# A change to a kernel

A Trainium2 kernel in Tile. Each change is traced through the code before it is run; then its result is given, and at the end why.

## The inputs

From the reference program:

~~~python
D_MODEL = 1024
BATCH = 1
SEQ = 256
DEPTH = 1
N_META = 16
DN_HEADS = 4
DN_HEAD_DIM = 128
DN_WIDTH = DN_HEADS * DN_HEAD_DIM
DN_CONV = 4
DN_CHUNK = 64
SB_HEADS = 8
SB_HEAD_DIM = 64
SB_WIDTH = SB_HEADS * SB_HEAD_DIM
SB_BLOCK = 128
N_BRANCH = 2
IN_COLS = 4 * DN_WIDTH + 2 * DN_HEADS + 3 * SB_WIDTH + N_BRANCH * D_MODEL
SPLIT_POINTS = [3 * DN_WIDTH, 4 * DN_WIDTH, 4 * DN_WIDTH + DN_HEADS, 4 * DN_WIDTH + 2 * DN_HEADS,
                4 * DN_WIDTH + 2 * DN_HEADS + 3 * SB_WIDTH]
COL_DN_V0 = 2 * DN_WIDTH
COL_SB_V0 = 4 * DN_WIDTH + 2 * DN_HEADS + 2 * SB_WIDTH
N_GROUPS = 4
EXPERTS_PER_GROUP = 8
TOP_K_IN_GROUP = 2
EXPERT_FF = 256
DEEPNORM_ALPHA = (2.0 * DEPTH) ** 0.25
DEEPNORM_BETA = (8.0 * DEPTH) ** -0.25
LN_EPS = 1e-5
RMS_EPS = 1e-6
kernel_name = "hybrid_gdn_stickbreak_hiermoe_block"
~~~

The reference program's inputs, by name, type and shape:

~~~text
x: float32 [1, 256, 1024]
meta_tokens: float32 [16, 1024]
ln_emb_g: float32 [1024]
ln_emb_b: float32 [1024]
w_in: float32 [1, 1024, 5640]
b_gate: float32 [1, 2, 1024]
dn_conv_w: float32 [1, 4, 1536]
dn_a_log: float32 [1, 4]
dn_dt_bias: float32 [1, 4]
dn_norm_g: float32 [1, 128]
w_branch_dn: float32 [1, 512, 1024]
w_branch_sb: float32 [1, 512, 1024]
w_out: float32 [1, 1024, 1024]
ln1_g: float32 [1, 1024]
ln1_b: float32 [1, 1024]
router_group_w: float32 [1, 1024, 4]
router_group_b: float32 [1, 4]
router_expert_w: float32 [1, 4, 1024, 8]
router_expert_b: float32 [1, 4, 8]
expert_w_gate: float32 [1, 4, 8, 1024, 256]
expert_w_up: float32 [1, 4, 8, 1024, 256]
expert_w_down: float32 [1, 4, 8, 256, 1024]
ln2_g: float32 [1, 1024]
ln2_b: float32 [1, 1024]
~~~

## The kernel

This version passes the check below. Parts that the changes do not touch are left out, as marked.

~~~python
from contextlib import ExitStack
import concourse.bass as bass
import concourse.tile as tile
from concourse import mybir
from concourse._compat import with_exitstack
F32 = mybir.dt.float32
F32R = mybir.dt.float32r
BF16 = mybir.dt.bfloat16
I32 = mybir.dt.int32
U32 = mybir.dt.uint32
AF = mybir.ActivationFunctionType
ALU = mybir.AluOpType
AX = mybir.AxisListType
PSUM = bass.MemoryType.PSUM
P = 128
D = 1024
KT = 8
NM = 16
NT = 256
L = NM + NT
HD = 4
HS = 8
NG = 4
EG = 8
NE = NG * EG
FF = 256
CAP = 64
QC = 32
NSLOT = 2 * NT
GU_EX, DN_EX = 4, 3
# ... lines 31 to 37 stand in the diff
POOL_ADD = ()
RT_AT = 2
XR_AT = (0, 6)
NW2 = 13
LN_EPS = 1e-5
RMS_EPS = 1e-6
ALPHA = 2.0 ** 0.25
NEG = -1.0e30
def f32(ap):
    return ap.bitcast(F32)
def bc(ap, shape):
    return ap.broadcast_to(shape)
def weave(fill, *chains):
    done = [0.0] * len(chains)
    live = [True] * len(chains)
    for _ in fill:
        for i, (g, n) in enumerate(chains):
            done[i] += n
            while live[i] and done[i] >= 1.0:
                done[i] -= 1.0
                live[i] = next(g, "end") != "end"
def drain(g):
    for _ in g:
        pass
@with_exitstack
def block_kernel(ctx: ExitStack, tc: tile.TileContext, io, out, dbg=None):
    nc = tc.nc
    V, A, G, T, S = nc.vector, nc.scalar, nc.gpsimd, nc.tensor, nc.sync
    ctx.enter_context(tc.manual_schedule(engines={mybir.EngineType.Pool}))
    A.preload_act_table_set("silu_and_others")
    const = ctx.enter_context(tc.tile_pool(name="const", bufs=1))
    psp_cm = tc.tile_pool(name="psp", bufs=1, space=PSUM)
    psp = psp_cm.__enter__()
    PB = {"acc": 2, "gd": 3, "sb": 3}
    def ps(tag, name):
        return psp.tile([P, 512], F32, tag=tag, bufs=PB[tag], name=name)
    def v4(t):
        return t.rearrange("p (h t) -> p h t", h=HD)
    late_cm = tc.tile_pool(name="late", bufs=1)
    lt = ctx.enter_context(late_cm)
    rg = ctx.enter_context(tc.tile_pool(name="rg", bufs=1, reuse_waits="tile"))
    br_cm = tc.tile_pool(name="br", bufs=1)
    br = br_cm.__enter__()
    ht_cm = tc.tile_pool(name="ht", bufs=1)
    ht = ht_cm.__enter__()
    pools = {"hx": ctx.enter_context(tc.tile_pool(name="hx", bufs=1, side="right", reuse_waits="tile"))}
    glp = ctx.enter_context(tc.tile_pool(name="glp", bufs=1, side="right", reuse_waits="tile"))
    x0_cm = tc.tile_pool(name="x0", bufs=1)
    x0 = x0_cm.__enter__()
    hx = pools["hx"].tile([P, 2048], F32, name="h1", tag="rd", bufs=1).rearrange("p (t d) -> p t d", t=2)
    xt = [hx[:, t, :] for t in range(2)]
    xm = x0.tile([NM, D], F32, name="xm")
    rows = x0.tile([P, P], F32, name="rows")
    S.dma_start(xm, io["meta_tokens"])
    S.dma_start(xt[0], io["x"][:P, :])
    A.dma_start(rows[0:8, :], io["ln_emb_g"].rearrange("(r p) -> r p", p=P))
    S.dma_start(xt[1], io["x"][P:, :])
    A.dma_start(rows[8:16, :], io["ln_emb_b"].rearrange("(r p) -> r p", p=P))
    A.dma_start(rows[16:64, :], io["dn_conv_w"].rearrange("j (r p) -> (j r) p", p=P))
    A.dma_start(rows[64:80, :], io["b_gate"].rearrange("j (r p) -> (j r) p", p=P))
    A.dma_start(rows[80:81, :], io["dn_norm_g"].rearrange("(r p) -> r p", p=P))
# ... lines 99 to 105 left out
    wba = ht.tile([P, KT, 8], F32, name="wba")
    alog = ht.tile([P, HD], F32, name="alog")
    dtb = ht.tile([P, HD], F32, name="dtb")
# ... lines 109 to 149 left out
    for i in range(5):
        T.matmul(ps("acc", f"warm{i}"), warm[:, :P], warm, start=True, stop=True)
    xstat = {}
    for i, xa, n in ((2, xm, NM), (0, xt[0], P), (1, xt[1], P)):
        xstat[i] = norm_stats(xa, n, f"e{i}")
    for i, xa, n in ((2, xm, NM), (0, xt[0], P), (1, xt[1], P)):
        mv, r = xstat[i]
        V.tensor_scalar(xa[:n], xa[:n], mv[:n, 0:1], r[:n], op0=ALU.subtract, op1=ALU.mult)
    ptr = ps("gd", "ptr")
    T.transpose(ptr[:, :NROW], rows[:NROW, :], ident[:NROW, :NROW])
    cols = ht.tile([P, NROW], F32, name="cols")
    A.copy(cols, ptr[:, :NROW])
    gcol = lambda k: cols[:, k:k + 1]
    bcol = lambda k: cols[:, 8 + k:9 + k]
    ccol = lambda j, r: cols[:, 16 + 12 * j + r:17 + 12 * j + r]
    bgcol = lambda r: cols[:, 64 + r:65 + r]
    ngcol = cols[:, 80:81]
    hTh = ht.tile([P, KT, L], F32R, name="hTh")
    hTl = ht.tile([P, KT, L], F32R, name="hTl")
    for k in range(KT):
        pt = ps("gd" if k % 2 else "sb", f"pt{k}")
        for xa, n, c0 in ((xt[0], P, NM), (xm, NM, 0), (xt[1], P, NM + P)):
            T.transpose(pt[:, c0:c0 + n], xa[:n, k * P:(k + 1) * P], ident[:n, :n])
        hf = x0.tile([P, L], F32, name=f"hf{k}", tag="hf", bufs=3)
        if k % 4:
            A.activation(hf, pt[:, :L], AF.Identity, bias=bcol(k), scale=gcol(k))
            V.tensor_copy(hTh[:, k, :], hf)
        else:
            V.tensor_scalar(hf, pt[:, :L], gcol(k), bcol(k), op0=ALU.mult, op1=ALU.add)
            A.copy(hTh[:, k, :], hf)
        V.tensor_sub(hTl[:, k, :], hf, f32(hTh[:, k, :]))
    x0_cm.__exit__(None, None, None)
    gs_cm = tc.tile_pool(name="gs", bufs=1, reuse_waits="tile")
    mx = gs_cm.__enter__()
    wring = []
    def load_split(src, name, pool=None, bufs=WB, sub=None):
        a, b = src.shape[1:]
        wring.append(name)
        raw = lt.tile([P, 1024], F32, name=f"wr_{name}", tag=f"wr{len(wring) % WR}").rearrange("p (a b) -> p a b", a=a)
        both = (pool or rg).tile([P, 2048], F32R, name=f"ws_{name}", tag="rd", bufs=bufs)
        wh, wl = (both[:, i * 1024:(i + 1) * 1024].rearrange("p (a b) -> p a b", a=a) for i in range(2))
        S.dma_start(raw, src)
        A.copy(wh, raw)
        (sub or V).tensor_sub(wl, raw, f32(wh))
        return wh, wl
    def mm3(pt, lh, ll, rh, rl, first, last):
        T.matmul(pt, lh, rh, start=first, stop=False)
        T.matmul(pt, lh, rl, start=False, stop=False)
        T.matmul(pt, ll, rh, start=False, stop=last)
    w_in = io["w_in"].rearrange("(k p) c -> p k c", p=P)
    todo, split = [], []
    def columns(c0, n, n0, use):
        todo.extend((c0 + j * P, n0, use, j) for j in range(n // P))
    def project(n):
        for _ in range(n):
            i = project.i
            while len(split) < min(i + WB, len(todo)):
                c = todo[len(split)][0]
                split.append(load_split(w_in[:, :, c:c + P], f"in{c}", sub=V if len(split) in DVE_SUB else G))
            c, n0, use, j = todo[i]
            wh, wl = split[i]
# ... lines 211 to 222 stand in the diff
    idb = const.tile([P, P], BF16, name="idb")
    ltb = const.tile([P, P], BF16, name="ltb")
    negu = ht.tile([P, P], BF16, name="negu")
    negm = ht.tile([P, P], BF16, name="negm")
    off = {b: ht.tile([P, P], F32, name=f"off{b}") for b in (4, 8, 16, 32, 64, 128)}
    n2 = ht.tile([P, P], F32, name="n2")
    def masks():
        G.memset(hsel, 1.0)
        G.affine_select(hsel, hsel, pattern=[[-16, HD]], compare_op=ALU.is_ge, fill=0.0, base=0, channel_multiplier=1)
        G.affine_select(hsel, hsel, pattern=[[16, HD]], compare_op=ALU.is_ge, fill=0.0, base=15, channel_multiplier=-1)
        yield
        G.tensor_sub(lt_, le, ident)
        G.tensor_copy(ltb, lt_)
        G.tensor_sub(ltm, lem, ident[:64, :64])
        yield
        G.tensor_copy(idb, ident)
        G.tensor_scalar(negu, gt, NEG, None, op0=ALU.mult)
        yield
        G.tensor_scalar(negm, gt, 1.0, -NEG, op0=ALU.subtract, op1=ALU.mult)
        yield
        for b, m in off.items():
            v, o = (t.rearrange("p (r c j) -> p r c j", c=2, j=b // 2) for t in (m, ones))
            G.affine_select(v, o, pattern=[[b, P // b], [256, 2], [0, b // 2]], compare_op=ALU.is_ge, fill=0.0, base=b // 2 - 1 - 256, channel_multiplier=-1)
            if b < P:
                G.affine_select(v, v, pattern=[[-b, P // b], [0, 2], [0, b // 2]], compare_op=ALU.is_ge, fill=0.0, base=0, channel_multiplier=1)
            yield
        G.memset(n2, -1.0)
        same(n2, 2, P)
        G.affine_select(n2, n2, pattern=[[-1, P]], compare_op=ALU.not_equal, fill=1.0, base=0, channel_multiplier=1)
        yield
    qkv = mx.tile([P, 12, L], F32, name="qkv")
    qT = lambda h: qkv[:, h, :]
    kT = lambda h: qkv[:, 4 + h, :]
    vT = lambda h: qkv[:, 8 + h, :]
    def conv_use(r):
        def use(pt, j):
            y = qkv[:, r + j, :]
            A.activation(y, pt[:, :L], AF.Identity, scale=ccol(3, r + j))
            for s in (1, 2, 3):
                V.scalar_tensor_tensor(y[:, s:], pt[:, :L - s], ccol(3 - s, r + j), y[:, s:], op0=ALU.mult, op1=ALU.add)
            A.activation(y, y, AF.Silu)
        return use
    zT = mx.tile([P, 4, NT], F32, name="zT")
    def z_use(pt, j):
        A.activation(zT[:, j, :], pt[:, NM:L], AF.Sigmoid)
        V.scalar_tensor_tensor(zT[:, j, :], pt[:, NM:L], ngcol, zT[:, j, :], op0=ALU.mult, op1=ALU.mult)
    odT = [br.tile([P, HD, NT], F32R, name=f"od{n}") for n in "hl"]
    sqT = mx.tile([P, 4, NT], F32, name="sqT")
    skT = mx.tile([P, 4, L], F32, name="skT")
    sv = [mx.tile([P, 512], F32, name=f"sv{i}") for i in range(2)]
    svm = [mx.tile([64, 512], F32, name=f"svm{i}") for i in range(2)]
    for t in svm:
        V.memset(t, 0.0)
    osT = [br.tile([P, 4, NT], F32R, name=f"os{n}") for n in "hl"]
    N0, N1 = NM + P, NM + 2 * P
    wms = [mx.tile([P, 64], F32, name=f"wm{i}") for i in range(4)]
    for w in wms:
        V.memset(w, 0.0)
    def sq_use(pt, j):
        A.copy(sqT[:, j, :], pt[:, NM:L])
    def sk_use(pt, j):
        A.copy(skT[:, j, :], pt[:, :L])
    def sv_use(pt, j):
        t = mx.tile([P, L], F32, name=f"svT{j}", tag="svT", bufs=2)
        A.copy(t, pt[:, :L])
        svt.append(t)
    svt = []
    def sv_turn():
        for j in range(4):
            while len(svt) <= j:
                yield
            yield
            t, pt2 = svt[j], ps("sb", f"psv{j}")
            for i, (n, c0) in enumerate(((P, NM), (P, NM + P), (NM, 0))):
                T.transpose(pt2[:n, i * P:(i + 1) * P], t[:, c0:c0 + n], ident)
            cs = slice(j * P, (j + 1) * P)
            for i in range(2):
                A.copy(sv[i][:, cs], pt2[:, i * P:(i + 1) * P])
                A.copy(svm[i][32 * i:32 * i + NM, cs], pt2[:NM, 2 * P:3 * P])
            yield
    gate = br.tile([P, 16, NT], F32, name="gate")
    def gate_use(pt, j):
        A.activation(gate[:, j, :], pt[:, NM:L], AF.Sigmoid, bias=bgcol(j))
    columns(512, 512, 0, conv_use(4))
    columns(2056, 512, NM, sq_use)
    columns(2568, 512, 0, sk_use)
    columns(0, 512, 0, conv_use(0))
    columns(1024, 512, 0, conv_use(8))
    columns(3080, 512, 0, sv_use)
# ... lines 312 to 339 stand in the diff
        T.transpose(pbt[:64, 16:24], baT[:, :64], ident[:8, :8])
        pb2 = pbt[:, :16].rearrange("p (c e) -> p c e", c=2)
        V.tensor_copy(bb[:, :8].rearrange("p (c h) -> p c h", c=2), pb2[:, :, :4])
        V.tensor_add(aa[:, :8].rearrange("p (c h) -> p c h", c=2), pb2[:, :, 4:], bc(dtb[:, None, :], [P, 2, HD]))
        V.tensor_copy(jm[:, 0, :], pbt[:64, 16:20])
        V.tensor_add(jm[:, 1, :], pbt[:64, 20:24], dtb[:64])
        V.tensor_mul(jm, jm, bc(hsel[:, None, :], [64, 2, HD]))
        V.tensor_reduce(bb[:64, 8:9], jm[:, 0, :], axis=AX.X, op=ALU.add)
        V.tensor_reduce(aa[:64, 8:9], jm[:, 1, :], axis=AX.X, op=ALU.add)
    gg = mx.tile([P, 9], F32, name="gg")
    beta = mx.tile([P, 9], F32, name="beta")
    dec = mx.tile([P, 3, 8], F32, name="dec")
    decm = mx.tile([64, 1], F32, name="decm")
    nedec = mx.tile([P, 8], F32, name="nedec")
    edec = lambda c: dec[:, 0, 4 * c:4 * c + 4]
# ... lines 355 to 363 stand in the diff
        V.tensor_copy(xin[:, 2, :8].rearrange("p (c h) -> p c h", c=2), bc(alog[:, None, :], [P, 2, HD]))
        V.memset(xin[64:, 2, 8:9], 0.0)
        je = mx.tile([64, HD], F32, name="je")
        V.tensor_mul(je, alog[:64], hsel)
        V.tensor_reduce(xin[:64, 2, 8:9], je, axis=AX.X, op=ALU.add)
        A.activation(xin, xin, AF.Exp)
        u, eal = xin[:, 1, :], xin[:, 2, :]
        V.tensor_scalar_add(beta, xin[:, 0, :], 1.0)
        V.reciprocal(beta, beta)
        zz = mx.tile([P, 9], F32, name="zz")
        V.tensor_scalar_add(zz, u, 2.0)
        V.reciprocal(zz, zz)
        V.tensor_mul(zz, zz, u)
        z2 = mx.tile([P, 9], F32, name="z2")
        V.tensor_mul(z2, zz, zz)
        poly = mx.tile([P, 9], F32, name="poly")
        V.tensor_scalar_mul(poly, z2, 1.0 / 17.0)
        for d in (15, 13, 11, 9, 7, 5, 3):
            V.scalar_tensor_tensor(poly, poly, 1.0 / d, z2, op0=ALU.add, op1=ALU.mult)
        V.scalar_tensor_tensor(poly, poly, 1.0, zz, op0=ALU.add, op1=ALU.mult)
        V.tensor_scalar_mul(poly, poly, 2.0)
        V.scalar_tensor_tensor(poly, aa, 0.0, poly, op0=ALU.max, op1=ALU.add)
        V.scalar_tensor_tensor(gg, poly, -1.0, eal, op0=ALU.mult, op1=ALU.mult)
        for _ in range(9):
            yield
        pdc = ps("gd", "pdc")
        T.matmul(pdc[:, 0:8], le, gg[:, :8], start=True, stop=True)
        T.matmul(pdc[:, 8:16], gt, gg[:, :8], start=True, stop=True)
        T.matmul(pdc[:, 16:24], ones, gg[:, :8], start=True, stop=True)
        T.matmul(pdc[:64, 24:25], gtm, gg[:64, 8:9], start=True, stop=True)
        A.activation(dec.rearrange("p a b -> p (a b)"), pdc[:, :24], AF.Exp)
        A.activation(decm, pdc[:64, 24:25], AF.Exp)
        V.tensor_scalar_mul(nedec, dec[:, 0, :], -1.0)
        yield
    def invert(n, nh, mtf, name, box, tag):
        bufs = 1 if n == 64 else 2
        def pst(nm):
            return ps(tag, f"{nm}{name}")[:n, :nh * n].rearrange("p (h t) -> p h t", h=nh)
        def level(b):
            mb = mx.tile([n, nh, n], F32R, name=f"mb{b}{name}", tag=f"mb{n}", bufs=2 * bufs)
            G.tensor_tensor(mb, mtf, bc(off[b][:n, None, :n], [n, nh, n]), op=ALU.mult)
            return mb
        pT = mx.tile([n, nh, n], F32R, name=f"pT{name}", tag=f"pT{n}", bufs=bufs)
        pN = mx.tile([n, nh, n], F32R, name=f"pN{name}", tag=f"pN{n}", bufs=bufs)
        V.tensor_mul(pT, mtf, bc(n2[:n, None, :n], [n, nh, n]))
        mb = level(4)
        yield
# ... lines 411 to 414 left out
        A.copy(pN, p0)
        yield
        b, top = 4, 16 if n == 64 else P
        while b <= top:
# ... lines 419 to 423 left out
            A.copy(xo, px)
# ... lines 425 to 440 left out
        V.tensor_sub(xo, bc(ident[:n, None, :n], [n, nh, n]), pe_)
# ... lines 442 to 447 left out
        box.append(tT)
# ... lines 449 to 451 left out
        return mx.tile([P, P], F32, name="junk", tag="junk", bufs=2)
    def meta(box):
        kTm = mx.tile([P, 64], F32, name="kTm")
        vTm = mx.tile([P, 64], F32, name="vTm")
        V.tensor_copy(kTm.rearrange("p (h t) -> p h t", h=HD), qkv[:, 4:8, :NM])
        yield
        pk = ps("sb", "pkm")
# ... lines 459 to 464 left out
        sm = mx.tile([64, 1], F32, name="sm")
        V.reciprocal(sm, ssm)
        V.tensor_mul(sm, sm, beta[:64, 8:9])
        vscm = mx.tile([64, P], F32, name="vscm")
        coefm = mx.tile([64, 1], F32, name="coefm")
        V.tensor_mul(coefm, sm, decm)
        coef4 = mx.tile([64, HD], F32, name="coef4")
        V.tensor_scalar(coef4, hsel, coefm, None, op0=ALU.mult)
        kdm = mx.tile([64, HD, P], F32, name="kdm")
        for h in range(HD):
            A.activation(kdm[:, h, :], pk[:64, :P], AF.Copy, scale=coef4[:, h:h + 1])
        yield
        am = mx.tile([64, 64], F32, name="am")
        V.tensor_scalar(am, gtm, gg[:64, 8:9], None, op0=ALU.mult)
        yield
        pd = ps("sb", "pdm")
        T.matmul(pd[:64, :64], am, lem, start=True, stop=True)
        T.matmul(pd[:64, 64:128], kTm, kTm, start=True, stop=True)
        em = mx.tile([64, 64], F32, name="em")
        A.activation(em, pd[:64, :64], AF.Exp)
        V.tensor_mul(em, em, ltm)
        mtfm = mx.tile([64, 1, 64], F32, name="mtfm")
        V.scalar_tensor_tensor(mtfm[:, 0, :], pd[:64, 64:128], sm, em, op0=ALU.mult, op1=ALU.mult)
        V.tensor_add(mtfm[:, 0, :], mtfm[:, 0, :], ident[:64, :64])
        yield
        inv = []
        yield from invert(64, 1, mtfm, "m", inv, "sb")
        while not v_there:
            yield "idle"
        V.tensor_copy(vTm.rearrange("p (h t) -> p h t", h=HD), qkv[:, 8:12, :NM])
        yield
        pv = ps("sb", "pvm")
        T.transpose(pv[:64, P:2 * P], vTm, ident)
        A.activation(vscm, pv[:64, P:2 * P], AF.Copy, scale=vsm)
        yield
        T.matmul(pv[:64, :P], inv[0][:, 0, :], vscm, start=True, stop=True)
        vpm = mx.tile([64, P], F32, name="vpm")
        A.copy(vpm, pv[:64, :P])
        yield
        pS = ps("sb", "pSm")
        for h in range(HD):
            T.matmul(pS[:, h * P:(h + 1) * P], kdm[:, h, :], vpm, start=True, stop=True)
        St = mx.tile([P, HD, P], F32, name="St0", tag="St", bufs=2)
        A.copy(St.rearrange("p h t -> p (h t)"), pS)
        box.append(St)
        yield
# ... lines 511 to 517 stand in the diff
        pD = v4(ps(tag, f"pD{c}"))
        for h in range(HD):
            T.matmul(pD[:, h, :], Aall[:, h, :], le, start=True, stop=False)
# ... lines 521 to 527 stand in the diff
        for h in range(HD):
            T.transpose(pk[:, h, :], kT(h)[:, tok], ident)
        ssk = mx.tile([P, HD], F32, name=f"ssk{c}")
        for h in range(HD):
            A.activation(junk(), pk[:, h, :], AF.Square, accum_out=ssk[:, h:h + 1])
        kd = None
        if c == 0:
            kd = mx.tile([P, HD, P], F32, name=f"kd{c}")
            V.tensor_mul(kd, pk, bc(esuf(c)[:, :, None], [P, HD, P]))
        V.tensor_scalar_add(ssk, ssk, RMS_EPS)
        s = mx.tile([P, HD], F32, name=f"s{c}")
        V.reciprocal(s, ssk[:, :HD])
        V.tensor_mul(s, s, beta[:, 4 * c:4 * c + 4])
        vs = mx.tile([P, HD], F32, name=f"vs{c}")
        G.tensor_tensor(vs, ssk[:, :HD], half[:, :HD], op=ALU.pow)
        yield
        pG = v4(ps(tag, f"pG{c}"))
        for h in range(HD):
            T.matmul(pG[:, h, :], kT(h)[:, tok], kT(h)[:, tok], start=True, stop=True)
        mtf = mx.tile([P, HD, P], F32, name=f"mtf{c}", tag="mtf", bufs=2)
        for h in range(HD):
            V.scalar_tensor_tensor(mtf[:, h, :], pG[:, h, :], s[:, h:h + 1], Es[:, h, :], op0=ALU.mult, op1=ALU.mult)
        V.tensor_add(mtf, mtf, bc(ident[:, None, :], [P, HD, P]))
        yield
        inv = []
        yield from invert(P, HD, mtf, f"c{c}", inv, tag)
        while not v_there:
            yield "idle"
        pq = v4(ps(tag, f"pq{c}"))
        for h in range(HD):
            T.transpose(pq[:, h, :], qT(h)[:, tok], ident)
        rq = mx.tile([P, HD], F32, name=f"rq{c}")
        for h in range(HD):
            A.activation(junk(), pq[:, h, :], AF.Square, accum_out=rq[:, h:h + 1])
        V.tensor_scalar(rq, rq, RMS_EPS, float(P), op0=ALU.add, op1=ALU.mult)
        G.tensor_tensor(rq, rq, mhalf, op=ALU.pow)
        yield
        pv = v4(ps(tag, f"pv{c}"))
        for h in range(HD):
            T.transpose(pv[:, h, :], vT(h)[:, tok], ident)
        vsc = mx.tile([P, HD, P], F32, name=f"vsc{c}", tag="vsc", bufs=2)
        V.tensor_mul(vsc, pv, bc(vs[:, :, None], [P, HD, P]))
        yield
        pQ = v4(ps(tag, f"pQ{c}"))
        for h in range(HD):
            T.matmul(pQ[:, h, :], kT(h)[:, tok], qT(h)[:, tok], start=True, stop=True)
        V.tensor_mul(E, pQ, E)
        box.append((kd, rq, s, inv[0], vsc, E))
        yield
    def scan_state(c, st, box):
        kd, rq, s, tT, vsc, QL = box[0]
        St = st[-1]
        tok = slice(NM + c * P, NM + (c + 1) * P)
        pkS = v4(ps("gd", f"pkS{c}"))
        for h in range(HD):
            T.matmul(pkS[:, h, :], kT(h)[:, tok], St[:, h, :], start=True, stop=True)
        for h in range(HD):
            V.scalar_tensor_tensor(vsc[:, h, :], pkS[:, h, :], nedec[:, 4 * c + h:4 * c + h + 1], vsc[:, h, :], op0=ALU.mult, op1=ALU.add)
        yield
        yield
        pvp = v4(ps("gd", f"pvp{c}"))
        for h in range(HD):
            T.matmul(pvp[:, h, :], tT[:, h, :], vsc[:, h, :], start=True, stop=True)
        vt = mx.tile([P, HD, P], F32, name=f"vt{c}", tag="vt", bufs=1)
        V.tensor_mul(vt, pvp, bc(s[:, :, None], [P, HD, P]))
        yield
# ... lines 594 to 600 stand in the diff
            pS = v4(ps("gd", f"pS{c}"))
            for h in range(HD):
                T.matmul(pS[:, h, :], kd[:, h, :], vt[:, h, :], start=True, stop=True)
            Sn = mx.tile([P, HD, P], F32, name=f"St{c + 1}", tag="St", bufs=2)
            for h in range(HD):
                V.scalar_tensor_tensor(Sn[:, h, :], St[:, h, :], etot(c)[:, h:h + 1], pS[:, h, :], op0=ALU.mult, op1=ALU.add)
            st.append(Sn)
        yield
        pqv = v4(ps("gd", f"pqv{c}"))
        for h in range(HD):
            T.matmul(pqv[:, h, :], QL[:, h, :], vt[:, h, :], start=True, stop=True)
        V.tensor_add(o, o, pqv)
        sso = mx.tile([P, HD], F32, name=f"sso{c}")
        for h in range(HD):
            A.activation(junk(), o[:, h, :], AF.Square, accum_out=sso[:, h:h + 1])
        V.tensor_mul(sso, sso, rq)
        V.tensor_mul(sso, sso, rq)
        V.tensor_scalar(sso, sso, 1.0 / P, RMS_EPS, op0=ALU.mult, op1=ALU.add)
        G.tensor_tensor(sso, sso, mhalf, op=ALU.pow)
# ... lines 620 to 632 stand in the diff
        if dbg and "odT" in dbg:
            S.dma_start(dbg["odT"][:, :, c * P:(c + 1) * P], of)
        yield
    def turns(*chains):
        live = list(chains)
        while live:
            for g in list(live):
                if next(g, "end") == "end":
                    live.remove(g)
                else:
                    yield
    def delta_net():
        st, boxes = [], ([], [])
        yield from gating()
# ... lines 647 to 652 stand in the diff
            pz = [ps("sb", f"pz{2 * j + e}") for e in range(2)]
            for c, (c0, n) in enumerate(((0, N0), (N0, N1))):
                for e, r in enumerate(half_):
                    T.matmul(pz[e][:, c0:c0 + n], sqT[r, j, c * P:(c + 1) * P], skT[r, j, :n], start=True, stop=False)
                for e in range(2):
                    T.matmul(pz[e][:, c0 + n - P:c0 + n], idb, negm, start=False, stop=True)
            for e in range(2):
                h = 2 * j + e
                sg = mx.tile([P, N0 + N1], F32, name=f"sg{h}", tag="sg", bufs=4)
                kp = mx.tile([P, N0 + N1], F32, name=f"kp{h}", tag="kp", bufs=2)
                A.activation(kp, pz[e][:, :N0 + N1], AF.Sigmoid, scale=-0.125)
                A.activation(sg, pz[e][:, :N0 + N1], AF.Sigmoid, scale=0.125)
                for c0, n in ((0, N0), (N0, N1)):
                    k_ = kp[:, c0:c0 + n][:, ::-1]
                    V.tensor_tensor_scan(k_, k_, bc(one1, [P, n]), 1.0, op0=ALU.mult, op1=ALU.mult)
                    V.tensor_mul(sg[:, c0 + NM:c0 + n - 1], sg[:, c0 + NM:c0 + n - 1], kp[:, c0 + NM + 1:c0 + n])
                wm = wms[h % 4]
                two = lambda t, o: t[:, o:o + 2 * N0].rearrange("p (c n) -> p c n", c=2)[:, :, :NM]
                V.tensor_mul(wm.rearrange("p (c n) -> p c n", c=2)[:, :, :NM], two(sg, 0), two(kp, 1))
                sgs[h] = sg, wm
        def turned(j):
            out = []
            for h in (2 * j, 2 * j + 1):
                sg, wm = sgs.pop(h)
                pw = ps("sb", f"pw{h}")
                for i, c0 in enumerate((NM, N0 + NM, N0 + NM + P)):
                    T.transpose(pw[:, i * P:(i + 1) * P], sg[:, c0:c0 + P], ident)
                T.transpose(pw[:64, 3 * P:4 * P], wm, ident)
                wT = mx.tile([P, 3, P], F32, name=f"wT{h}", tag="wT", bufs=2)
                A.copy(wT.rearrange("p a b -> p (a b)"), pw[:, :3 * P])
                wTm = mx.tile([64, P], F32, name=f"wTm{h}", tag="wTm", bufs=2)
                V.tensor_copy(wTm, pw[:64, 3 * P:4 * P])
                out.append((wT, wTm))
            return out
        def values(j, ws_):
            po = ps("sb", f"po{j}")
            for i in range(4):
                for e, (wT, wTm) in enumerate(ws_):
                    o, hc = po[half_[e]], slice(64 * (2 * j + e), 64 * (2 * j + e) + 64)
                    if i == 0:
                        T.matmul(o[:, :NT], sv[0][:, hc], wT[:, :2, :].rearrange("p a b -> p (a b)"), start=True, stop=False)
                    elif i == 1:
                        T.matmul(o[:, P:NT], sv[1][:, hc], wT[:, 2, :], start=False, stop=False)
                    else:
                        c = i - 2
                        T.matmul(o[:, c * P:(c + 1) * P], svm[c][:, hc], wTm, start=False, stop=c == 1)
            osf = mx.tile([P, NT], F32, name=f"osf{j}", tag="osf", bufs=2)
            A.copy(osf, po[:, :NT])
            A.copy(osT[0][:, j, :], osf)
            V.tensor_sub(osT[1][:, j, :], osf, f32(osT[0][:, j, :]))
            if dbg and "osT" in dbg:
                S.dma_start(dbg["osT"][:, j, :], osf)
        scores(0)
        yield
        for j in range(4):
            if j + 1 < 4:
                scores(j + 1)
                yield
            ws_ = turned(j)
            yield
            values(j, ws_)
            yield
    def parameter_rows():
        for _ in range(32):
            yield
        G.memset(f32(RB), 0.0)
        G.memset(self_, 0.0)
        G.memset(lnr, 0.0)
        G.memset(asc, 1.0)
        for i in (0, 32):
            G.affine_select(self_, self_, pattern=[[-1, 24]], compare_op=ALU.not_equal, fill=1.0, base=-i, channel_multiplier=1)
        for i, v in ((40, ALPHA), (32, 1.0), (8, ALPHA)):
            G.affine_select(asc, asc, pattern=[[0, 1]], compare_op=ALU.is_ge, fill=v, base=-i, channel_multiplier=1)
        for i, nm in enumerate(("ln1_g", "ln1_b", "ln2_g", "ln2_b", "ln_emb_g", "ln_emb_b")):
            for r in (0, 32):
                S.dma_start(lnr[r + 4 * i:r + 4 * i + 4, :], io[nm].rearrange("(n c) -> n c", n=4))
        V.tensor_scalar(lnr, lnr, asc, None, op0=ALU.mult)
        A.copy(sel, self_)
        A.copy(RB[:24], lnr[:24])
        A.copy(lnh[32:], lnr[32:])
        V.tensor_sub(RB[32:], lnr[32:], f32(lnh[32:]))
    def row(pt, i, n, start, stop):
        for q in range(2):
            c = 4 * i + 2 * n + q
# ... lines 737 to 744 stand in the diff
    wr = glp.tile([P, 512], F32, name="wr", tag="gl", bufs=1)[:, :KT * (NG + NE)].rearrange("p (k c) -> p k c", k=KT)
    S.dma_start(wr[:, :, :NG], io["router_group_w"].rearrange("(k p) c -> p k c", p=P))
    for g in range(NG):
        S.dma_start(wr[:, :, NG + g * EG:NG + (g + 1) * EG], io["router_expert_w"][g].rearrange("(k p) e -> p k e", p=P))
    weave(project(20), (svc, 1.0), (dn, R3), (sbr, R4), (parameter_rows(), 1.0))
    drain(dn)
    drain(sbr)
    pe_cm.__exit__(None, None, None)
    gs_cm.__exit__(None, None, None)
    ht_cm.__exit__(None, None, None)
    ex_cm = tc.tile_pool(name="ex", bufs=1, side="right", reuse_waits="tile")
    ex = ctx.enter_context(ex_cm)
    raw = {}
    pools["ex"], pools["rg"] = ex, rg
    gu_order = ["ex"] * GU_EX + ["ee"] * GU_EE + ["mp"] * GU_MP
    dn_order = ["ex"] * DN_EX + ["rg"] * WB + ["hx"]
    taken = {"gu": 0, "rd": 0}
    def unit(tag, name):
        order = gu_order if tag == "gu" else dn_order
        k = order[taken[tag] % len(order)]
        taken[tag] += 1
        return pools[k].tile([P, 4096 if tag == "gu" else 2048], F32, name=name, tag=tag, bufs=order.count(k))
    def load_gu(*es):
        for e in es:
            if e < NE:
                raw[e] = [unit("gu", f"gu{e}").rearrange("p (a k f) -> p a k f", a=2, k=KT), None]
                for a_, nm in enumerate(("expert_w_gate", "expert_w_up")):
                    S.dma_start(raw[e][0][:, a_], io[nm][e].rearrange("(p k) f -> p k f", k=KT))
    def load_dn(*es):
        for e in es:
            if e < NE:
                raw[e][1] = unit("rd", f"dn{e}").rearrange("p (r d) -> p r d", r=2)
                S.dma_start(raw[e][1], io["expert_w_down"][e].rearrange("(p r) d -> p r d", r=2))
    keep = ctx.enter_context(tc.tile_pool(name="keep", bufs=1, side="right"))
    tl_cm = tc.tile_pool(name="tl", bufs=1, side="right", reuse_waits="tile")
    tl = tl_cm.__enter__()
    mgT = [tl.tile([P, KT, NT], F32R, name=f"mg{n}") for n in "hl"]
    stream, ahead = [], []
    for f in range(0, KT, 2):
        for nm in ("w_branch_dn", "w_branch_sb"):
            stream.append((io[nm][:, f * P:(f + 2) * P].rearrange("(k p) c -> p k c", p=P), f"{nm}{f}"))
    for n in range(2):
        for k in range(0, KT, 2):
            stream.append((io["w_out"][k * P:(k + 2) * P, n * 512:(n + 1) * 512].rearrange("(k p) c -> p k c", p=P), f"o{n}{k}"))
    def weights(i):
        while len(ahead) < min(i + WB, 13):
            src, name = stream[len(ahead)]
            ahead.append(load_split(src, name, sub=G if len(ahead) in POOL_SUB else V))
        return ahead[i]
    ln1r = tl.tile([2 * KT, P], F32, name="ln1r")
    S.dma_start(ln1r[:KT, :], io["ln1_g"].rearrange("(r p) -> r p", p=P))
    S.dma_start(ln1r[KT:, :], io["ln1_b"].rearrange("(r p) -> r p", p=P))
# ... lines 797 to 801 left out
    def router():
        S.dma_start(bias[:, :NG], io["router_group_b"].partition_broadcast(P))
        S.dma_start(bias[:, NG:], io["router_expert_b"].partition_broadcast(P))
        S.dma_start(g1, io["ln1_g"].rearrange("(p k) -> p k", k=KT))
        S.dma_start(b1, io["ln1_b"].rearrange("(p k) -> p k", k=KT))
        plc = ps("gd", "plc")
        T.transpose(plc[:, :2 * KT], ln1r, ident[:2 * KT, :2 * KT])
        ln1c = tl.tile([P, 2 * KT], F32, name="ln1c")
        A.copy(ln1c, plc[:, :2 * KT])
        for i, (o, c) in enumerate(((wrb, KT), (wr, 0))):
            G.tensor_tensor(o, wr, bc(ln1c[:, c:c + KT][:, :, None], [P, KT, NG + NE]), op=ALU.mult)
            V.tensor_reduce(wrk[:, i, :], o.rearrange("p k c -> p c k"), axis=AX.X, op=ALU.add)
        pws = ps("gd", "pws")[:, :2 * (NG + NE)].rearrange("p (i c) -> p i c", i=2)
        T.matmul(pws, bc(one1, [P, P]), wrk, start=True, stop=True)
        V.tensor_add(bias, bias, pws[:, 0, :])
        V.tensor_copy(wsum, pws[:, 1, :])
    def residual(n):
        for i, op in ((4, ALU.mult), (5, ALU.add)):
            pt = ps("gd", f"pem{i}{n}")
            row(pt, i, n, True, True)
            gb = tl.tile([P, 512], F32, name=f"gb{i}{n}", tag="gbr", bufs=2)
            A.copy(gb, pt)
# ... lines 824 to 826 left out
    for f in range(0, KT, 2):
        ws = [(weights(f), odT), (weights(f + 1), osT)]
        for j in range(2):
            cs = slice(j * P, (j + 1) * P)
            pts = []
            for b, ((wh, wl), o_) in enumerate(ws):
                pt = ps("acc" if b else "sb", f"pbr{f + j}_{b}")
                for k in range(4):
                    mm3(pt[:, :NT], wh[:, k, cs], wl[:, k, cs], o_[0][:, k, :], o_[1][:, k, :], k == 0, k == 3)
                pts.append(pt)
# ... lines 837 to 841 left out
            A.copy(mgT[0][:, f + j, :], t0)
# ... lines 843 to 851 left out
    wo = wo_cm.__enter__()
# ... lines 853 to 858 left out
    def logits_half(t, n):
        pt = ps("sb", f"h1T{t}{n}")
# ... lines 861 to 863 left out
        A.copy(h1T, pt.rearrange("p (k t) -> p k t", k=4))
# ... lines 865 to 867 left out
    def logits(t, pool):
# ... lines 869 to 872 left out
        V.tensor_scalar(nmr, nmu, r, None, op0=ALU.mult)
# ... lines 874 to 876 left out
        A.activation(h1[t], h1[t], AF.Identity, bias=nmr, scale=r)
        for l_, n in ((xnh, "h"), (xnl, "l")):
            l_.append(pool.tile([P, 1024], F32R, name=f"xn{n}{t}", tag=f"xn{t}{n}").rearrange("p (k q) -> p k q", k=KT))
        A.dma_start(spill[t * P:(t + 1) * P, :], h1[t])
        A.copy(xnh[t], hv[t])
# ... lines 882 to 896 left out
    def route(t):
# ... lines 898 to 901 left out
        d3 = bc(desc[:, None, :], [P, NG, EG])
        x3 = lambda m: bc(m[:, :, None], [P, NG, EG])
# ... lines 904 to 906 left out
        V.tensor_reduce(b, a, axis=AX.X, op=ALU.max)
        V.tensor_scalar(og, a, b, None, op0=ALU.is_equal)
        x, ms = el, []
        for i in range(2):
# ... lines 911 to 917 left out
            ms.append(m)
# ... lines 919 to 922 left out
        gaps.append((ms, og))
        if t == 0:
            gap(0)
    plgs = [ps("gd", f"plg{t}")[:, :NG + NE] for t in range(2)]
    for n in range(2):
        pts = [ps("acc", f"pw{n}_{t}") for t in range(2)]
# ... lines 929 to 934 left out
        for t, i in steps:
            wh, wl = ws[i] if n else weights(8 + i)
            ts_ = slice(t * P, (t + 1) * P)
            for k in range(2):
                kk = 2 * i + k
                mm3(pts[t], mgT[0][:, kk, ts_], mgT[1][:, kk, ts_], wh[:, k, :], wl[:, k, :], kk == 0, kk == KT - 1)
# ... lines 941 to 967 left out
    ms = tc.manual_schedule(engines={mybir.EngineType.PE, mybir.EngineType.Activation, mybir.EngineType.DVE})
    ms.__enter__()
# ... lines 970 to 988 left out
    def warm_up(src, n, name):
        pwm = pm("g", name)
        for _ in range(n):
# ... lines 992 to 1004 left out
    V.tensor_tensor_scan(offs[:, 1:], bc(one1, [P, NE]), rkc[:, 2, :], 1.0, op0=ALU.mult, op1=ALU.add)
# ... lines 1006 to 1008 left out
    A.copy(cnt, pr[:1, 2 * NE:3 * NE])
    at_pos = rtn[0]
    pos = rt("pos", 2, NE)
    V.tensor_add(pos, rk, bc(offs[:, None, :NE], [P, 2, NE]))
    V.scalar_tensor_tensor(pos, rk, float(CAP), pos, op0=ALU.is_lt, op1=ALU.mult)
    at_q2 = rtn[0]
    q2, psel = rt("q2", 2, 2, NE), rt("psel", 2, 2)
    V.tensor_mul(q2, AA, bc(pos[:, None, :, :], [P, 2, 2, NE]))
    V.tensor_reduce(psel, q2, axis=AX.X, op=ALU.add)
# ... lines 1018 to 1049 left out
    def slot_at(e, eng):
        if e in early:
            return early.pop(e)
        et = mybir.EngineType.Activation if eng is A else mybir.EngineType.DVE
        return nc.values_load(offi[0:1, e:e + 1], engines=(et,), min_val=0, max_val=min(NSLOT, e * CAP))
    def slots(u, i, eng, part=0):
# ... lines 1056 to 1060 left out
        (A.copy if eng is A else V.tensor_copy)(xsd[u, part][:, :, w * i:w * i + w], win)
# ... lines 1062 to 1093 left out
    def rest():
# ... lines 1095 to 1102 left out
        V.scalar_tensor_tensor(t0, rk, 1.0, asb, op0=ALU.add, op1=ALU.mult)
        V.tensor_scalar_add(mrk, t0, -1.0)
        ge, gp = r2("ge", NG), r2("gp")
        V.tensor_sub(ge, gl, bc(gm, [P, 2, NG]))
        A.activation(ge, ge, AF.Sigmoid, scale=-1.0)
        ws_ = []
        for i in range(2):
            w_ = r2(f"w{i}")
            A.activation(w_, dm, AF.Sigmoid, scale=(1.0, -1.0)[i])
            ws_.append(w_)
# ... lines 1113 to 1121 left out
        V.tensor_reduce(gp, ge, axis=AX.X, op=ALU.add)
        V.reciprocal(gp, gp)
        for i, w_ in enumerate(ws_):
            V.tensor_mul(w_, w_, gp)
            V.tensor_mul(CW[i], AA[:, i], bc(w_, [P, 2, NE]))
        V.tensor_add(cov, CW[0], CW[1])
        V.scalar_tensor_tensor(cov, rk, float(CAP), cov, op0=ALU.is_ge, op1=ALU.mult)
# ... lines 1129 to 1157 left out
    def ranks():
# ... lines 1159 to 1161 left out
        A.copy(rkT, prk[:NE, :NT])
    def scatter_map(u, part=0):
        pt = ptd[u, part] = pm("t", f"pt{u}{part}")
        for e, c in cols_of(u):
            T.matmul(pt[c, NT:], bc(idb[:NE, e:e + 1], [NE, QC]), rkT, start=True, stop=True)
# ... lines 1167 to 1172 left out
    def turn(u, part=0):
# ... lines 1174 to 1177 left out
        A.copy(hd[(u + part) % 2], pt[:, :NT].rearrange("p (r s) -> p r s", r=2))
    yyn = [0]
    def down(u, n, tag, part=0, at=None):
        py = pm(tag, f"py{u}{n}{part}")
# ... lines 1182 to 1186 left out
        A.copy(yy[:, 0, :], py)
# ... lines 1188 to 1197 left out
    def overflow(t, hT, ow):
# ... lines 1199 to 1205 left out
        with tc.For_i(0, NE, 1) as e:
# ... lines 1207 to 1209 left out
            for k2 in range(0, KT, 2):
                ogu = ow[:, :1024].rearrange("p (i k f) -> p i k f", k=2, i=2)
                for i, nm in enumerate(("expert_w_gate", "expert_w_up")):
                    S.dma_start(ogu[:, i], io[nm][one].rearrange("o (p k) f -> p (o k) f", k=KT)[:, k2:k2 + 2, :])
# ... lines 1214 to 1223 left out
            A.copy(oT.rearrange("p a b -> p (a b)"), pt[:, :NT])
            for n in range(2):
                cs_ = slice(n * 512, (n + 1) * 512)
                odn = ow[:, 1024:].rearrange("p (r d) -> p r d", r=2)
                S.dma_start(odn, io["expert_w_down"][one].rearrange("o (p r) d -> p (o r) d", r=2)[:, :, cs_])
# ... lines 1229 to 1231 left out
    three = (mybir.EngineType.PE, mybir.EngineType.Activation, mybir.EngineType.DVE)
# ... lines 1233 to 1235 left out
    def four(u):
# ... lines 1237 to 1243 left out
        most = nc.values_load(cmi[0:1, u:u + 1], engines=three, min_val=0, max_val=NT)
# ... lines 1245 to 1308 left out
    def second_rows():
        both = unit("rd", "gb").rearrange("p (t d) -> p t d", t=2)
        g2b2.extend(both[:, i, :] for i in range(2))
        for i, n, tag in ((2, 0, "g"), (3, 0, "y"), (2, 1, "g"), (3, 1, "t")):
            pt = pm(tag, f"ln2{i}{n}")
            row(pt, i, n, True, True)
            A.copy(g2b2[i - 2][:, n * 512:(n + 1) * 512], pt)
# ... lines 1316 to 1342 left out
    A.activation(o, y[1][1], AF.Identity, bias=nr2[:, 1, :], scale=rs2[:, 1, :])
# ... lines 1344 to 1351 left out
_SHAPES = {
    "x": (NT, D), "meta_tokens": (NM, D), "ln_emb_g": (D,), "ln_emb_b": (D,), "w_in": (D, 5640), "b_gate": (2, D),
    "dn_conv_w": (4, 1536), "dn_a_log": (HD,), "dn_dt_bias": (HD,), "dn_norm_g": (P,), "w_branch_dn": (512, D),
# ... lines 1355 to 1358 left out
def kernel(**inputs):
    import numpy as np
    import concourse.bacc as bacc
    from concourse.bass_utils import run_bass_kernel_spmd
    nc = bacc.Bacc("TRN2", target_bir_lowering=False, num_devices=1, dynamic_dma_scratch_size=1024)
    arrays, io = {}, {}
    for name, shape in _SHAPES.items():
        a = np.ascontiguousarray(np.asarray(inputs[name]).reshape(shape))
        arrays[name] = a
        io[name] = nc.dram_tensor(name, shape, mybir.dt.from_np(a.dtype), kind="ExternalInput").ap()
    out = nc.dram_tensor("out", (NT, D), F32, kind="ExternalOutput").ap()
    with tile.TileContext(nc) as tc:
        block_kernel(tc, io, out)
    r = run_bass_kernel_spmd(nc, [arrays], core_ids=[0])
    return r.results[0]["out"].reshape(1, NT, D)
~~~

## The check

Each version is built for the chip and then run in the instruction-level simulator with its race detector on. The run must end, and the outputs must be finite and agree with the reference within bounds. A version can fail by a data race, a semaphore race, a deadlock, NaN or inf, wrong values, a read of memory that it has not written, or a refusal by the build. The simulator fills memory that was never written with NaN and refuses most reads of bytes that still belong to an earlier tile. Tile gives a tile its slot at its first write; tiles of one tag take their slots in the order in which the code first writes them, while other ready work may be reordered; a deadlock over slots is found when the kernel is built.

## Change 1, to the kernel above

~~~diff
--- before.py
+++ after.py
@@ -31,7 +31,7 @@
 GU_EE, GU_MP = 2, 1
 WB = 3
 WR = 3
-R1, R2, R3, R4 = 1.15, 0.8, 0.35, 0.22
+R1, R2, R3, R4 = 1.0, 0.8, 0.35, 0.22
 DVE_SUB = (6, 8, 10)
 NW1 = 9
 POOL_SUB = (1, 3)
@@ -211,12 +211,22 @@
             pt = ps("sb" if i % 2 and i < 4 else "acc", f"pj{c}")
             for k in range(KT):
                 mm3(pt[:, n0:L], wh[:, k, :], wl[:, k, :], hTh[:, k, n0:], hTl[:, k, n0:], k == 0, k == KT - 1)
+                if i == 0:
+                    mm3(pba[:8, :L], wbh[:, k, :], wbl[:, k, :], hTh[:, k, :], hTl[:, k, :], k == 0, k == KT - 1)
                 if k == KT - 1:
                     use(pt, j)
                     project.i += 1
                 if k % 2:
                     yield
     project.i = 0
+    A.dma_start(wba, io["w_in"][:, 2048:2056].rearrange("(k p) c -> p k c", p=P))
+    A.dma_start(alog, io["dn_a_log"].partition_broadcast(P))
+    A.dma_start(dtb, io["dn_dt_bias"].partition_broadcast(P))
+    wbh = mx.tile([P, KT, 8], F32R, name="wbh")
+    wbl = mx.tile([P, KT, 8], F32R, name="wbl")
+    V.tensor_copy(wbh, wba)
+    V.tensor_sub(wbl, wba, f32(wbh))
+    pba = ps("acc", "pba")
     hsel = ht.tile([64, HD], F32, name="hsel")
     lt_ = ht.tile([P, P], F32, name="lt_")
     ltm = ht.tile([64, 64], F32, name="ltm")
@@ -312,28 +322,17 @@
     columns(1536, 512, NM, z_use)
     columns(3592, 2 * D, NM, gate_use)
     mk = masks()
-    pe_cm = tc.manual_schedule(engines={mybir.EngineType.PE})
-    pe_cm.__enter__()
-    weave(project(4), (mk, 0.375))
-    A.dma_start(wba, io["w_in"][:, 2048:2056].rearrange("(k p) c -> p k c", p=P))
-    A.dma_start(alog, io["dn_a_log"].partition_broadcast(P))
-    A.dma_start(dtb, io["dn_dt_bias"].partition_broadcast(P))
-    wbh = mx.tile([P, KT, 8], F32R, name="wbh")
-    wbl = mx.tile([P, KT, 8], F32R, name="wbl")
-    V.tensor_copy(wbh, wba)
-    V.tensor_sub(wbl, wba, f32(wbh))
-    pba = ps("acc", "pba")
-    for k in range(KT):
-        mm3(pba[:8, :L], wbh[:, k, :], wbl[:, k, :], hTh[:, k, :], hTl[:, k, :], k == 0, k == KT - 1)
     baT = mx.tile([8, 64 + NT], F32, name="baT")
     bb = mx.tile([P, 9], F32, name="bb")
     aa = mx.tile([P, 9], F32, name="aa")
     jm = mx.tile([64, 2, HD], F32, name="jm")
     V.memset(bb, 0.0)
     V.memset(aa, 0.0)
-    A.copy(baT[:, 64:], pba[:8, NM:L])
-    A.copy(baT[:, :64].rearrange("p (h t) -> p h t", h=HD), bc(pba[:8, None, :NM], [8, HD, NM]))
     def gate_columns():
+        A.copy(baT[:, 64:], pba[:8, NM:L])
+        A.copy(baT[:, :64].rearrange("p (h t) -> p h t", h=HD), bc(pba[:8, None, :NM], [8, HD, NM]))
+        for _ in range(2):
+            yield
         pbt = ps("gd", "pbt")
         for c in range(2):
             T.transpose(pbt[:, c * 8:c * 8 + 8], baT[:, 64 + c * P:64 + (c + 1) * P], ident[:8, :8])
@@ -355,9 +354,7 @@
     esuf = lambda c: dec[:, 1, 4 * c:4 * c + 4]
     etot = lambda c: dec[:, 2, 4 * c:4 * c + 4]
     def gating():
-        for _ in range(2):
-            yield
-        gate_columns()
+        yield from gate_columns()
         xin = mx.tile([P, 3, 9], F32, name="xin")
         V.tensor_scalar_mul(xin[:, 0, :], bb, -1.0)
         V.scalar_tensor_tensor(xin[:, 1, :], aa, -1.0, aa, op0=ALU.mult, op1=ALU.min)
@@ -511,7 +508,7 @@
     def local(c, box):
         tok = slice(NM + c * P, NM + (c + 1) * P)
         tag = ("gd", "sb")[c]
-        Aall = mx.tile([P, HD, P], F32, name=f"Aall{c}", tag="gtmp", bufs=2)
+        Aall = mx.tile([P, HD, P], F32, name=f"Aall{c}", tag="gtmp", bufs=3)
         gc = gg[:, 4 * c:4 * c + 4]
         V.tensor_mul(Aall, bc(gt[:, None, :], [P, HD, P]), bc(gc[:, :, None], [P, HD, P]))
         yield
@@ -521,7 +518,7 @@
             T.matmul(pD[:, h, :], idb, negu, start=False, stop=True)
         E = mx.tile([P, HD, P], F32, name=f"E{c}", tag="E", bufs=2)
         A.activation(E, pD, AF.Exp)
-        Es = mx.tile([P, HD, P], F32, name=f"Es{c}", tag="gtmp", bufs=2)
+        Es = mx.tile([P, HD, P], F32, name=f"Es{c}", tag="gtmp", bufs=3)
         V.tensor_mul(Es, E, bc(lt_[:, None, :], [P, HD, P]))
         yield
         pk = v4(ps(tag, f"pk{c}"))
@@ -594,7 +591,7 @@
         pqS = v4(ps("gd", f"pqS{c}"))
         for h in range(HD):
             T.matmul(pqS[:, h, :], qT(h)[:, tok], St[:, h, :], start=True, stop=True)
-        o = mx.tile([P, HD, P], F32, name=f"o{c}", tag="gtmp", bufs=2)
+        o = mx.tile([P, HD, P], F32, name=f"o{c}", tag="gtmp", bufs=3)
         for h in range(HD):
             A.activation(o[:, h, :], pqS[:, h, :], AF.Copy, scale=edec(c)[:, h:h + 1])
         if c == 0:
@@ -620,13 +617,15 @@
         V.tensor_mul(sso, sso, rq)
         for h in range(HD):
             A.activation(o[:, h, :], o[:, h, :], AF.Copy, scale=sso[:, h:h + 1])
-        yield
-        yield
-        yield
+        os_.append(o)
+        yield
+    os_ = []
+    def out_turned(c):
+        o = os_[c]
         poT = v4(ps("gd", f"poT{c}"))
         for h in range(HD):
             T.transpose(poT[:, h, :], o[:, h, :], ident)
-        of = mx.tile([P, HD, P], F32, name=f"of{c}", tag="gtmp", bufs=2)
+        of = mx.tile([P, HD, P], F32, name=f"of{c}", tag="gtmp", bufs=3)
         V.tensor_mul(of, poT, zT[:, :, c * P:(c + 1) * P])
         A.copy(odT[0][:, :, c * P:(c + 1) * P], of)
         V.tensor_sub(odT[1][:, :, c * P:(c + 1) * P], of, f32(odT[0][:, :, c * P:(c + 1) * P]))
@@ -647,6 +646,11 @@
         yield from turns(local(0, boxes[0]), local(1, boxes[1]), meta(st))
         for c in range(2):
             yield from scan_state(c, st, boxes[c])
+            yield
+        for c in range(2):
+            for _ in range(2):
+                yield
+            yield from out_turned(c)
     def stick_breaking():
         sgs, half_ = {}, [slice(64 * e, 64 * e + 64) for e in range(2)]
         def scores(j):
@@ -737,8 +741,12 @@
             T.matmul(pt[:, q * NT:(q + 1) * NT], bc(sel[:, c:c + 1], [56, P]), RB, start=start, stop=stop)
     dn = delta_net()
     sbr = stick_breaking()
+    pe_cm = tc.manual_schedule(engines={mybir.EngineType.PE})
+    pe_cm.__enter__()
+    weave(project(1), (mk, 0.75))
+    weave(project(3), (mk, 0.75), (dn, 1.0))
     svc = sv_turn()
-    weave(project(8), (mk, 0.375), (dn, R1))
+    weave(project(8), (mk, 1.0), (dn, R1))
     weave(project(8), (dn, R1))
     v_there.append(True)
     weave(project(4), (dn, R2), (svc, 1.0))
~~~

### Trace

1. The diff, hunk by hunk.
 - `R1` goes from 1.15 to 1.0.
 - `project`: at `i == 0` a second accumulation, `pba[:8, :L]`, is interleaved with `pt`.
 - The DMAs of `wba`, `alog`, `dtb`, the tiles `wbh`/`wbl` and `pba` (tag `acc`, 2 bufs) move up, before the masks.
 - The old copies of those lines, the PE manual schedule and `weave(project(4), (mk, 0.375))` leave. The two `baT` copies move into `gate_columns`, now a generator with two yields.
 - `gating` uses `yield from gate_columns()`.
 - Tag `gtmp` goes to `bufs=3` for Aall, Es, o and of.
 - `scan_state` ends with `os_.append(o)`; the tail becomes `out_turned(c)`.
 - `delta_net` adds yields and runs `out_turned` after both scans.
 - The driver opens `pe_cm` later, weaves `project(1)`, then `project(3)` with `dn`, then `mk` at 1.0.

2. Names: who binds what before its use? `pba`, `wbh`, `wbl` are bound in the block after `project` is defined and before `project(1)` iterates. `os_ = []` is bound before any `next(dn)`. `wba`, `alog`, `dtb` are `ht` tiles declared near the top. `mx` is entered before `wring = []`, so `mx.tile` for `wbh` is valid. `pe_cm` is still bound before its `__exit__`. All names resolve.

3. Are the weights of `pba` written before the first read? `A.dma_start(wba, ...)`, then `V.tensor_copy(wbh, wba)` and `V.tensor_sub(wbl, ...)` come before `project(1)` in the code, and `hTh`/`hTl` were filled in the earlier loop. Tile draws the waits from that order. The operands and shapes are those of the removed loop: 8 output partitions and 272 fp32 columns, 1088 bytes, inside a 2 KiB bank.

4. Can two open accumulation groups destroy each other? `pj512` and `pba` alternate at k = 0..7, each with `start` at k == 0 and `stop` at k == 7. The Trainium skill's PSUM page says a first-matmul flag clears the bits of one whole bank in the written quadrants, so groups sharing a bank and quadrant would lose sums. Each `ps` tile is `[P, 512]` F32, 2048 bytes, a full bank; the two tiles are live together and so take different slots of `acc`. The groups do not meet.

5. Does `acc` run out? First writes: `pj512` (i=0), then `pba`, then i=2 (i=1 and i=3 use `sb`), then i=4. The tile at i=2 needs the release of `pj512`, read by `conv_use` at i=0, or that of `pba`. The tile at i=4 needs another release. `pba` is read by the two `A.copy` lines into `baT`, traced at the first `next(dn)`, which falls on the first yield of `project(3)` (i=1, k=1). They wait only for the matmuls of i=0. PE order therefore has the producers of every release ahead of the tile that waits.

6. Are the masks traced before their readers? `masks` has 1 (hsel) + 1 (lt_, ltb, ltm) + 1 (idb, negu) + 1 (negm) + 6 (off) + 1 (n2) = 11 yields. In `project(1)` there are four yields; sums at 0.75 give 0.75, 1.5, 1.25, 1.0, so three advances: hsel, lt_, idb/negu. In `project(3)` twelve yields give nine more, 12 in all, which covers the end. `hsel` is read in `gate_columns` on the third `next(dn)`, after it was traced. `weave` tests `"end"` on the exhausted `mk` in the next call and stops.

7. `dn` against the projected columns. Twelve `next(dn)` calls fall in `project(3)`: two end at the yields of `gate_columns`, the third does `pbt` and the gating arithmetic, the third to eleventh stop at the nine waits, the twelfth does `pdc`. `local` and `meta` start on the thirteenth, the first yield of `project(8)`. `use(pt, j)` of i=3 precedes the last yield of `project(3)`, so all four heads of `kT`, and `qkv[:, 4:8, :NM]`, are written. `negu`, `n2` and `off` exist too. The q and v columns are i=12..19, finished before `v_there.append(True)`; their readers stand behind `while not v_there`.

8. Is `zT` written before `out_turned` reads it? z is i=24..27, traced at yields 4, 8, 12, 16 of `project(20)`. Fewest `dn` yields after `v_there`: 3 for each `local`, 4 for `meta`, 10 in all; two scans of five yields plus one each, 12; then two more: 24. The read of `zT` is in the 25th call. `project(4)` at 0.8 supplies 12; the other 13 at 0.35 need about 38 yields of `project(20)`. That is past yield 16, so every z column is there.

9. The `gtmp` ring. First writes: Aall0, Aall1, Es0, Es1, o0, o1, of0, of1 over three slots. Es1 waits for an Aall, last read by the `pD` matmuls. o0 and o1 come after the Es tiles were read for `mtf`. Both o tiles are now live together, which leaves the third slot to of0. of1 can take the slot of o0 or of0; o0 is last read by the transposes of `out_turned(0)`, of0 by `V.tensor_sub` there, all earlier in PE order and code order. No slot cycle follows.

10. Does moving the output turn lose a dependency? `o` is scaled by `A.activation` in `scan_state`, and `out_turned` transposes the same tile object, so the tracked edge remains. `odT` is read in the branch matmuls after `drain(dn)`, which finishes both calls. `scan_state(1)` takes `st[-1]`, appended by scan 0.

11. Can a held `sb` bank block the PE queue? `pvm` is held over one yield of `meta`. At one project tile per four yields, `sv_turn` writes one `psv` per four yields, and `local(1)` writes one `sb` tile per round. With three slots and `pvm` in one, the other two are freed by ACT or DVE readers that need no later PE work. The bodies partly left out in `invert` are not altered.

12. Pool order: masks and the `load_split` subtractions interleave in program order. The fourth subtraction waits for a ring slot freed by the matmuls of i=0, already ahead on PE. PE waits for Pool items traced earlier only. No loop forms.

13. Space: `gtmp` grows by one `[P, 4, 128]` F32 buffer, 2 KiB per partition; `wbh` and `wbl` only change place. The full total needs lines left out.

14. Weighing: no access was found without its producer ahead of it. The riskiest new access is the `acc` slot held by `pba` from i=0; the `A.copy(baT[:, 64:], pba[:8, NM:L])` and its companion, traced at the first `next(dn)`, close it. The residual risk is the 2 KiB of SBUF. The forecast is a pass.

Verdict before the run: it passes the check (chance of passing: 83 in 100).

### Result

The version passed the check. It also gave the right result on a Trainium2 chip.

## Why change 1 passed

A near version read memory that it had not written, or went out of bounds:

~~~text
RuntimeError: Attempt to read data for sbuf tensor n2_266 (id: 63) accessed memory that's uninitialized
~~~

From that version to this one:

~~~diff
--- before.py
+++ after.py
@@ -744,8 +744,8 @@
     pe_cm = tc.manual_schedule(engines={mybir.EngineType.PE})
     pe_cm.__enter__()
-    weave(project(1), (mk, 0.375))
-    weave(project(3), (mk, 0.375), (dn, 1.0))
+    weave(project(1), (mk, 0.75))
+    weave(project(3), (mk, 0.75), (dn, 1.0))
     svc = sv_turn()
-    weave(project(8), (mk, 0.375), (dn, R1))
+    weave(project(8), (mk, 1.0), (dn, R1))
     weave(project(8), (dn, R1))
     v_there.append(True)
~~~

The easiest break was the order of trace between `masks()` and its readers. `n2` is written on the eleventh advance of `mk`. It is first read by `V.tensor_mul(pT, mtf, bc(n2[:n, None, :n], [n, nh, n]))`, in the fifth call of `local(0)`. The twelve yields of `project(3)` drive `dn` through gating, so `local(0)` starts on call 13. With three chains taking turns, its fifth call is call 25, on yield 13 of the first `project(8)`.

Here `weave(project(1), (mk, 0.75))` gives 3 advances and `weave(project(3), (mk, 0.75), (dn, 1.0))` gives 9, so `n2` is written within `project(3)`, at its yield 11.

At 0.375 those lines give 1 and 4 advances. The other 6 need 16 yields of `project(8)`, three after the read. A reader that the code traces before the writer gets no edge to it, which fits the near run's message about `n2_266` as uninitialized; the message names the tile, not the reader, so that reader is likely. The deciding rule comes from the code: `weave` order fixes trace order. The rate 1.0 in the first `project(8)` then has nothing left to trace.

The trace in hindsight. Step 6 decided it: eleven yields in `masks`, three advances and then nine, twelve in all. Step 7 joined it to the readers by placing the start of `local` on call 13 with "`negu`, `n2` and `off` exist too". One detail of step 7 is off: `turns` yields after each chain, so call 13 starts only `local(0)`, and `meta` starts on call 15; the later start does no harm. Step 11 rests partly on left-out lines of `invert`, and step 13 on a space total that the printed lines do not form; the result settles both, as the build accepted the kernel and no slot deadlock was met. Step 14 put the main risk in the `acc` slot of `pba`, while the near version's failure shows that the `mk` rates carried it.

To carry over. When a change starts a generator earlier in a `weave`, count by hand the yield at which each tile is first written in one chain and first read in the other, and compare the two.
